# A change to a kernel

A Trainium2 kernel in Tile. Each change is traced through the code before it is run; then its result is given, and at the end why.

## The inputs

From the reference program:

~~~python
D_MODEL = 1024
BATCH = 1
SEQ = 512
DEPTH = 1
D_FF = 2816
HEAD_DIM = 64
NSA_HEADS = 8
NSA_KV_GROUPS = 2
NSA_HPG = NSA_HEADS // NSA_KV_GROUPS
CMP_BLOCK = 32
CMP_STRIDE = 16
CMP_HIDDEN = 256
SEL_BLOCK = 64
SEL_TOP_N = 16
SEL_Q_BLOCK = 64
WINDOW = 512
WIN_Q_BLOCK = 128
FOX_HEADS = 8
FOX_Q_BLOCK = 128
MEM_LEN = 256
MEM_HEADS = 4
MEM_HEAD_DIM = D_MODEL // MEM_HEADS
NUM_BUCKETS = 32
MAX_DISTANCE = 128
RMS_EPS = 1e-6
NEG_INF = -1e30
FORCE_BONUS = 1e4
NSA_Q = NSA_HEADS * HEAD_DIM
NSA_KV = NSA_KV_GROUPS * HEAD_DIM
FOX_W = FOX_HEADS * HEAD_DIM
IN_SPLITS = (NSA_Q, NSA_KV, NSA_KV, NSA_KV, NSA_KV, NSA_KV, NSA_KV, 3 * NSA_HEADS,
             FOX_W, FOX_W, FOX_W, FOX_HEADS, D_MODEL, D_MODEL)
IN_WIDTH = NSA_Q + 6 * NSA_KV + 3 * NSA_HEADS + 3 * FOX_W + FOX_HEADS + 2 * D_MODEL
DEPTH_2 = 2
N_HEADS = 16
N_KV_HEADS = 4
GROUP = N_HEADS // N_KV_HEADS
ATTN_WIDTH = N_HEADS * HEAD_DIM
KV_WIDTH = N_KV_HEADS * HEAD_DIM
WINDOW_2 = 128
BLOCK = 128
def setup_inputs(seed=0):
    out = dict(first_inputs(seed))
    for name, value in second_inputs(seed + 1).items():
        if name != "x":
            out[name + "_2"] = value
    return out
def setup_inputs(seed=0):
    import zlib
    import numpy as np
    out = dict(_drawn_inputs(seed))
    spreads = {}
    factors = {'ffn1_norm': 6.493,
     'mix_norm': 6.283,
     'cmp_pos_k': 5.714,
     'mem_q_norm': 8.0,
     'mem_kv_norm': 8.0,
     'ffn2_norm': 7.308,
     'norm_g_2': 2.905,
     'attn_sinks_2': 8.0}
    for name, (base, spread) in spreads.items():
        noise = np.random.default_rng([zlib.crc32(name.encode()), seed]).standard_normal(out[name].shape)
        drawn = base * np.exp(spread * noise) if base else spread * noise
        out[name] = __import__('jax').numpy.asarray(drawn.astype(out[name].dtype))
    for name, factor in factors.items():
        out[name] = (out[name] * factor).astype(out[name].dtype)
    return out
~~~

## The kernel

This version passes the check below. Parts that the changes do not touch are left out, as marked.

~~~python
import math
from contextlib import ExitStack
import numpy as np
import concourse.bass as bass
import concourse.tile as tile
from concourse import mybir
from concourse._compat import with_exitstack
F32 = mybir.dt.float32
F32R = mybir.dt.float32r
BF16 = mybir.dt.bfloat16
AF = mybir.ActivationFunctionType
OP = mybir.AluOpType
AX = mybir.AxisListType
P = 128
S = 512
DM = 1024
KD = DM // P
FF = 2816
NF = FF // P
HD = 64
ML = 256
# ... lines 22 to 32 left out
def tile_net(ctx: ExitStack, tc: tile.TileContext, A: dict, out: bass.AP):
    nc = tc.nc
    ctx.enter_context(tc.manual_schedule(engines={mybir.EngineType.PE}))
    pool = ctx.enter_context(tc.tile_pool(name="keep", bufs=1))
    wp = ctx.enter_context(tc.tile_pool(name="w", bufs=3))
    tp = ctx.enter_context(tc.tile_pool(name="tmp", bufs=2))
# ... lines 39 to 41 left out
    def nm(s):
        uid[0] += 1
        return f"{s}_{uid[0]}"
    def area(name, side="left"):
        return tc.tile_pool(name=nm(name), bufs=1, side=side, reuse_waits="tile")
    def bank(tag):
        return ps.tile([P, 512], F32, tag=tag, bufs=2, name=nm(tag))
    def mmb():
        return bank("mm")
    def scb():
        return bank("sc")
    def trb():
        return bank("tr")
    def pvb():
        return bank("pv")
    def tmp(dt=F32):
        return tp.tile([P, S], dt, tag="t", bufs=5, name=nm("t"))
    def small(w, tag):
        return tp.tile([P, w], F32, tag=tag, bufs=4, name=nm(tag))
    def copy(o, i, scale=1.0):
        return nc.scalar.activation(o, i, AF.Copy, scale=scale)
    def low(o, i, h, eng=None):
        (eng or nc.vector).tensor_sub(o, i, h.bitcast(F32))
    def split(oh, ol, t, scale=None):
        if scale is None:
            copy(oh, t)
            low(ol, t, oh)
        else:
            copy(oh, t, scale)
            nc.vector.scalar_tensor_tensor(ol, t, scale, oh.bitcast(F32),
                                           op0=OP.mult, op1=OP.subtract)
# ... lines 73 to 85 left out
    def weights(src, n=DM, out=None, cuts=1):
        raw = wp.tile([P, DM], F32, tag="wr", name=nm("wr"))
        hi, lo = out or (wp.tile([P, DM], F32R, tag="wh", name=nm("wh")),
                         wp.tile([P, DM], F32R, tag="wl", name=nm("wl")))
        for z in range(cuts):
            c = slice(n * z // cuts, n * (z + 1) // cuts)
            nc.sync.dma_start(raw[:, c], src[:, c])
            last_high[0] = copy(hi[:, c], raw[:, c])
            low(lo[:, c], raw[:, c], hi[:, c])
        return hi, lo
    def three(o, sh, sl, mh, ml, start, stop):
        nc.tensor.matmul(o, sh, mh, start=start, stop=False)
        nc.tensor.matmul(o, sh, ml, start=False, stop=False)
        nc.tensor.matmul(o, sl, mh, start=False, stop=stop)
    def gemm_steps(o, src, kts, mh, ml, m=P, ws=None):
        base = 0
        while base < kts:
            n = min(KD, kts - base)
            hi, lo = ws or weights(src[:, base * m : (base + n) * m], n * m)
            ws = None
            for k in range(n):
                c = slice(k * m, (k + 1) * m)
                three(o, hi[:, c], lo[:, c], mh[base + k], ml[base + k],
                      base + k == 0, base + k == kts - 1)
                yield
            base += n
    def gemm(*args, **kw):
        for _ in gemm_steps(*args, **kw):
            pass
    def drain(steps):
        for _ in steps:
            pass
    def advance(steps, n):
        for _ in range(n):
            next(steps)
    class Backlog:
        def __init__(self):
            self.jobs = []
        def add(self, steps, n):
            self.jobs.append([steps, n])
            return self.jobs[-1]
        def left(self):
            return sum(j[1] for j in self.jobs)
        def fill(self, n):
            while n > 0 and self.jobs:
                job = self.jobs[0]
# ... lines 132 to 135 left out
                if job[1] == 0:
                    for _ in job[0]:
                        pass
                    self.jobs.pop(0)
        def need(self, job):
            while job in self.jobs:
                self.fill(1)
    class Unit:
        def __init__(self, scores, turns, products, needs=(), later=0):
            self.scores, self.turns, self.products = scores, turns, products
            self.needs, self.later = needs, later
    def run(units, backlog, tail=6, lag=2, look=2, hold=1):
        slots = sum(len(u.scores) for u in units) + tail
        at = 0
        starts = []
        for u in units:
            starts.append((at, u))
            at += len(u.scores)
        turns = []
        products = []
        slot = 0
        rate = 0.0
        def one_slot(score):
# ... lines 159 to 162 left out
            rate += backlog.left() / max(1, slots - slot)
            half = 2 * int(rate) // 3
            backlog.fill(half)
            if score:
                score()
            if turns and turns[0][0] <= slot:
                _, t, p = turns.pop(0)
                t()
                if p:
                    products.append((slot + hold, p))
            backlog.fill(int(rate) - half)
            rate -= int(rate)
            if products and products[0][0] <= slot:
                products.pop(0)[1]()
        for u in units:
# ... lines 178 to 180 left out
            for t, p in zip(u.turns, u.products):
                turns.append((slot + lag + u.later - 1, t, p))
        while turns or products:
            one_slot(None)
            slot += 1
    def square_in(acc, t, first, last=False, scale=1.0):
        n = t.shape[-1]
        if first:
            nc.scalar.activation(acc, t, AF.Square, scale=scale)
        else:
            q = tmp()
            nc.scalar.activation(q[:, :n], t, AF.Square, scale=scale)
            (nc.vector if last else nc.gpsimd).tensor_add(acc, acc, q[:, :n])
    def rstd_from(v, r):
        n = v.shape[-1]
        lg = tmp()
        nc.scalar.activation(lg[:, :n], v, AF.Ln)
        refined(lg[:, :n], v, r)
    def refined(lg, v, r):
        n = v.shape[-1]
        r0 = tmp()
        nc.scalar.activation(r0[:, :n], lg, AF.Exp, scale=-0.5)
        q = tmp()
        nc.vector.tensor_mul(q[:, :n], r0[:, :n], r0[:, :n])
        nc.vector.scalar_tensor_tensor(q[:, :n], q[:, :n], -0.5, v, op0=OP.mult, op1=OP.mult)
        nc.vector.scalar_tensor_tensor(r, q[:, :n], 1.5, r0[:, :n], op0=OP.add, op1=OP.mult)
    def pieces(acc):
        n = acc.shape[-1]
        ah = tmp(F32R)[:, :n]
        al = tmp(F32R)[:, :n]
        split(ah, al, acc)
        return ah, al
    def total(acc):
# ... lines 214 to 217 left out
        b = scb()
# ... lines 219 to 221 left out
    def rstd(acc, r):
        b = total(acc)
        n = b.shape[-1]
        v = tmp()
        nc.vector.tensor_scalar(v[:, :n], b, 1.0 / DM, EPS, op0=OP.mult, op1=OP.add)
        rstd_from(v[:, :n], r)
    def new_acc():
        return tp.tile([P, S], F32, tag="acc", bufs=2, name=nm("acc"))
    def new_rstd():
        return tp.tile([P, S], F32, tag="rstd", bufs=3, name=nm("rstd"))
    def prep_tile(k, t, gain_col, acc):
        split(xh[k], xl[k], t, gain_col)
        square_in(acc, t, k == 0, k == KD - 1)
    cur = [A["xT"]]
    def residual(body, next_tile):
        nacc = new_acc()
        nxt = dr.tile([DM, S], F32, name=nm("xd"))
        for m in range(KD):
            t = tp.tile([P, S], F32, tag="xs", bufs=3, name=nm("xs"))
            nc.sync.dma_start(t, cur[0][P * m : P * (m + 1), :])
            body(m, t)
            next_tile(m, t, nacc)
            nc.scalar.dma_start(nxt[P * m : P * (m + 1), :], t)
        cur[0] = nxt
        return nacc
    def out_project(src, yh, yl, next_tile, scale=None):
        def body(m, t):
            b = mmb()
            gemm(b, src[m], len(yh), yh, yl)
            if scale is not None:
                nc.vector.scalar_tensor_tensor(t, t, scale[0](m), scale[1], op0=OP.mult,
                                               op1=OP.mult)
            nc.vector.tensor_add(t, t, b)
        return residual(body, next_tile)
    def columns(r, col, n):
        b = trb()
# ... lines 258 to 261 left out
    def token_major_steps(src, col, toks, sh, sl, dst, before=None, early=False):
        banks = [pvb() for _ in range(toks // 2)]
        for q in range(2):
            hi, lo = weights(src[q])
            if before and early and q:
                before()
            for t in range(toks):
                b = banks[t // 2][:, 256 * (t % 2) : 256 * (t % 2) + 256]
                tk = slice(t * P, (t + 1) * P)
                for k4 in range(4):
                    k = 4 * q + k4
                    c = slice(k4 * 256, k4 * 256 + 256)
                    first = k == 0 and t % 2 == 0
                    last = k == KD - 1 and t % 2 == 1
                    mm = nc.tensor.matmul
                    mm(b, sh[k][:, tk], hi[:, c], start=first, stop=False, skip_group_check=True)
                    mm(b, sh[k][:, tk], lo[:, c], start=False, stop=False, skip_group_check=True)
                    mm(b, sl[k][:, tk], hi[:, c], start=False, stop=last, skip_group_check=True)
                    yield
                if q and t % 2:
                    if before and not early and t == 1:
                        before()
                    for z in (t - 1, t):
                        dst(z, banks[z // 2][:, 256 * (z % 2) : 256 * (z % 2) + 256],
                            col[:, z : z + 1])
    def token_major(*args):
        for _ in token_major_steps(*args):
            pass
    def store_v(vt, heads):
        def dst(t, b, col):
            split(vt[:, t, heads[0] : heads[1], 0, :], vt[:, t, heads[0] : heads[1], 1, :],
                  b.rearrange("p (h d) -> p h d", d=HD), col)
# ... lines 294 to 321 stand in the diff
                        for steps in both:
                            advance(steps, 1)
                    for steps in both:
                        drain(steps)
                    held.append((f, pg, pu))
                    continue
                steps = gemm_steps(pg, wgu[f, 0], KD, xh, xl)
                if f == hold:
                    advance(steps, 4)
                    rstd(acc, r)
                    for h in held:
                        up_gate(*h)
                drain(steps)
# ... lines 335 to 351 stand in the diff
            def go():
                if i == 0:
                    st["p"] = pp.tile([P, 1280], F32, tag="P", bufs=2, name=nm("P"))
                    st["nmx"] = small(4, "nmx")
                    st["sm"] = small(4, "sm")
                q, kd, kl = qk()
                pr, nmx, sm = st["p"], st["nmx"], st["sm"]
                n = P * (i + 1)
                b = scb()
                c = slice(P * i, P * (i + 1))
                nc.tensor.matmul(b[:, :n], q[:, c], kd[:, :n], start=True, stop=False)
                nc.tensor.matmul(b[:, :n], q[:, c], kl[:, :n], start=False, stop=not diag)
                if diag:
                    nc.tensor.matmul(b[:, P * i : n], ident_bf, cmask_bf, start=False, stop=True)
                sc = pp.tile([P, S], F32, tag="S", bufs=2, name=nm("S"))
                nc.vector.tensor_tensor_reduce(
                    out=sc[:, :n], in0=b[:, :n], in1=bias(i), op0=OP.add, op1=OP.min,
# ... lines 369 to 372 left out
                if i % 2:
                    g = slice(i - 1, i + 1)
# ... lines 375 to 377 left out
                    for z in (i - 1, i):
                        w = pr[:, OFF[z] : OFF[z] + P * (z + 1)]
                        nc.gpsimd.tensor_scalar(w, w, sm[:, z : z + 1], 1.0, op0=OP.mult,
                                                op1=OP.mult)
            return go
        def turn(j):
            def go():
                pr = st["p"]
                b = trb()
# ... lines 387 to 390 left out
                ph = pp.tile([P, S], F32R, tag="ph", bufs=3, name=nm("ph"))
                pl = tp.tile([P, S], F32R, tag="xs", bufs=3, name=nm("pl"))
                split(ph[:, :n], pl[:, :n], b[:, :n])
                st[j] = ph[:, :n], pl[:, :n]
            return go
        def product(j):
            def go():
                acc_b = open_acc() if j == 0 else open_acc.bank[0]
                ph, pl = st[j]
                nc.tensor.matmul(acc_b[:, P * j :], v(j), ph, start=first and j == 0, stop=False)
                nc.tensor.matmul(acc_b[:, P * j :], v(j), pl, start=False,
                                 stop=last and j == NQ - 1)
                if j == NQ - 1 and close_acc:
                    close_acc(acc_b)
            return go
        n4 = range(NQ)
        return Unit([score(i) for i in n4], [turn(j) for j in n4], [product(j) for j in n4], needs)
    class Accumulator:
        def __init__(self, lead=None):
            self.bank = [None]
            self.lead = lead
        def __call__(self):
            if self.bank[0] is None:
                self.bank[0] = pvb()
                if self.lead:
                    self.lead(self.bank[0])
            return self.bank[0]
    def fold(acc_b, o, e):
# ... lines 419 to 436 stand in the diff
        nc.sync.dma_start(rep, rb.unsqueeze(1).to_broadcast([8, P, 640]))
    def forget(gf, bfc):
        fx = tmp()
        nc.vector.tensor_scalar(fx[0:8, :], gf[0:8, :], bfc, None, op0=OP.add)
        ab = tmp()
        nc.scalar.activation(ab[0:8, :], fx[0:8, :], AF.Abs)
        nc.scalar.activation(ab[0:8, :], ab[0:8, :], AF.Exp, scale=-1.0)
        nc.scalar.activation(ab[0:8, :], ab[0:8, :], AF.Ln, bias=ones[0:8, 0:1])
        nc.vector.scalar_tensor_tensor(fx[0:8, :], fx[0:8, :], 0.0, ab[0:8, :],
                                       op0=OP.min, op1=OP.subtract)
        on8 = tmp()
        nc.vector.memset(on8[0:8, :], 1.0)
        cs = tmp()
        nc.vector.tensor_tensor_scan(cs[0:8, :], on8[0:8, :], fx[0:8, :], 0.0,
                                     op0=OP.mult, op1=OP.add)
        nc.vector.tensor_scalar(cs[0:8, :], cs[0:8, :], -1.0, None, op0=OP.mult)
        cdram = dr.tile([8, S], F32, name="cdram")
        nc.sync.dma_start(cdram, cs[0:8, :])
        return cdram
    def blocks(cp, t, which):
        pos = cp.tile([P, 2, 16], F32, name=nm("pos"))
        nc.sync.dma_start(pos, A["cpos"][which])
        st = cp.tile([P, DM], F32, name=nm("st"))
# ... lines 460 to 462 left out
        for par in range(2):
            for g in range(2):
                for hf in range(2):
                    nc.gpsimd.tensor_tensor(
# ... lines 467 to 470 left out
                        op=OP.add)
        return st
    def compress_steps(mp, sb, which, kch, kcl, vcb, tails):
        b = mmb()
        for q in range(4):
            hi, lo = weights(A["cw1"][which, q])
            for k in range(4):
                c = slice(P * k, P * k + P)
                d = slice(256 * k, 256 * k + 256)
                nc.tensor.matmul(b[:, :256], sb[q][:, c], hi[:, d], start=q + k == 0, stop=False)
                nc.tensor.matmul(b[:, :256], sb[q][:, c], lo[:, d], start=False, stop=q + k == 6)
# ... lines 482 to 484 left out
        cub = tmp()[0:64, :256]
        copy(cub, b[64:128, :256])
        nc.vector.tensor_add(u, b[0:64, :256], cub)
        nc.vector.tensor_mul(cub, u, u)
        nc.vector.tensor_scalar(cub, cub, 0.044715, 1.0, op0=OP.mult, op1=OP.add)
        nc.vector.tensor_mul(cub, cub, u)
        nc.scalar.activation(cub, cub, AF.Tanh, scale=math.sqrt(2.0 / math.pi))
        nc.vector.scalar_tensor_tensor(u, cub, 1.0, u, op0=OP.add, op1=OP.mult)
        def head():
            bt = trb()
# ... lines 495 to 497 left out
            nc.vector.tensor_scalar(hT[:, :P], bt[:, :P], 0.5, None, op0=OP.mult)
            nc.sync.dma_start(w2[:, : 256 - P * which], A["cw2v" if which else "cw2k"])
        def tail():
            b2 = trb()
            if which == 0:
# ... lines 503 to 505 left out
                for g in range(2):
                    rw = slice(64 * g, 64 * g + 64)
                    c = slice(32 * g, 32 * g + 32)
                    copy(kch[:, g, g, :], b2[:, c])
                    low(kcl[rw, g, g, :], b2[rw, c], kch[rw, g, g, :])
            else:
# ... lines 512 to 514 left out
                for g in range(2):
                    rw = slice(32 * g, 32 * g + 32)
                    up = slice(64 + 32 * g, 64 + 32 * g + 32)
                    split(vcb[rw, g, 0, :], vcb[rw, g, 1, :], b2[rw, :64])
                    copy(vcb[up, g, :, :], vcb[rw, g, :, :].bitcast(F32))
        hw = mp.tile([P, S], F32, tag=("on0", "yf5")[which], name=nm("hw"))
        hT, w2 = hw[:, :P], hw[:, P : P + 256]
        tails.extend((head, tail))
    def mixer(acc, rep, next_tile, aside):
        with area("mix") as mp:
            ofh = [mp.tile([P, S], F32R, tag=f"of{k}", name=nm("ofh")) for k in range(4)]
            ofl = [mp.tile([P, S], F32R, tag=f"of{4 + k}", name=nm("ofl")) for k in range(4)]
            spare = [[(tp if t == "acc" else mp).tile([P, S], F32R, tag=t, bufs=1 + (t == "acc"),
# ... lines 528 to 544 left out
            def project_steps(slot, scale, form, *out):
                b = mmb()
                yield from gemm_steps(b, A["mfm"][slot], KD, xh, xl)
                t = tmp()
                if scale is None:
                    nc.vector.tensor_mul(t, b, r)
                else:
                    nc.vector.scalar_tensor_tensor(t, b, scale, r, op0=OP.mult, op1=OP.mult)
                form(*out, t)
            def gate_steps(slot, t):
                b = mmb()
                yield from gemm_steps(b, A["mfm"][slot], KD, xh, xl)
                nc.vector.tensor_mul(t, b, r)
                nc.scalar.activation(t, t, AF.Tanh, scale=0.5)
            def up_steps(t, src, oh, ol):
                b = mmb()
                yield from gemm_steps(b, src, 4, oh, ol)
                nc.vector.scalar_tensor_tensor(t, t, 1.0, b, op0=OP.add, op1=OP.mult)
# ... lines 563 to 565 left out
            def mixed(*jobs):
                for _ in range(KD):
                    for j in jobs:
                        next(j)
                        yield
                for j in jobs:
# ... lines 572 to 576 left out
            with area("fox") as fp:
                vf = fp.tile([P, NQ, 8, 2, HD], F32R, name="vf")
                with area("cmp") as cp:
                    bb = []
                    for which in range(2):
                        bb.append(mmb())
                        steps = gemm_steps(bb[which], A["mfm"][8 + which], KD, xh, xl)
                        if which == 1:
                            advance(steps, 4)
                            rstd(acc, r)
                        each(steps)
                    bg = trb()
                    raw = wp.tile([P, DM], F32, tag="wr", name=nm("wr"))
                    nc.sync.dma_start(raw[:, :256], A["mgf"])
                    wg = wp.tile([P, DM], F32R, tag="wh", name=nm("wh"))[:, :512]
                    wv = wg.rearrange("p (k z c) -> p k z c", z=2, c=32)
                    split(wv[:, :, 0, :], wv[:, :, 1, :],
                          raw[:, :256].rearrange("p (k c) -> p k c", c=32))
                    for k in range(KD):
                        c = slice(64 * k, 64 * k + 64)
                        nc.tensor.matmul(bg[0:64, :], wg[:, c], xh[k], start=k == 0, stop=False)
                        nc.tensor.matmul(bg[0:64, :], wg[:, c], xl[k], start=False,
                                         stop=k == KD - 1)
                    gf = tmp()
                    copy(gf[0:32, :], bg[32:64, :])
                    nc.vector.tensor_add(gf[0:32, :], bg[0:32, :], gf[0:32, :])
                    nc.vector.tensor_mul(gf[0:32, :], gf[0:32, :], r[0:32, :])
                    steps = token_major_steps(A["mvf"][0], rcol, NQ, xh, xl, store_v(vf, (0, 4)),
# ... lines 605 to 608 left out
                    for which in range(2):
                        t = tmp()
                        nc.vector.tensor_mul(t, bb[which], r)
                        sts.append(blocks(cp, t, which))
                    bt = trb()
# ... lines 614 to 618 left out
                    nc.vector.tensor_scalar(gates, gates, 0.5, 0.5, op0=OP.mult, op1=OP.add)
                    each(token_major_steps(A["mvf"][1], rcol, NQ, xh, xl, store_v(vf, (4, 8))))
                    for st, parts in zip(sts, spare):
                        for q in range(4):
                            t = st[:, 256 * q : 256 * q + 256].rearrange("p (k c) -> p k c", c=64)
                            hl = parts[q].rearrange("p (k z c) -> p k z c", z=2, c=64)
                            tc.keep_in_program_order(
                                nc.scalar.activation(hl[:, :, 0, :], t, AF.Copy))
                            low(hl[:, :, 1, :], t, hl[:, :, 0, :])
                with area("foxq") as xp, area("att") as ap:
# ... lines 629 to 668 left out
            with area("nsa") as np_, area("att") as ap:
                on += [mp.tile([P, S], F32, tag=f"on{k}", name=nm("on")) for k in range(4)]
# ... lines 671 to 675 left out
                def side_steps(m):
                    sgs.append(mp.tile([P, S], F32, tag=f"of{m}", name=nm("sg")))
# ... lines 678 to 723 left out
    def fox_units(p, xp, ap, qk, vf, ofh, ofl, needs):
        res = {}
        units = []
        for e in range(2):
            h = 2 * p + e
            def close(acc_b, e=e):
                if e == 0:
                    res["o"] = xp.tile([P, S], F32, tag="o", bufs=1, name=nm("o"))
                fold(acc_b, res["o"], e)
                if e == 1:
                    split(ofh[p], ofl[p], res["o"])
# ... lines 735 to 755 left out
    def nsa_units(np_, ap, p, st, ks, vsw, kch, kcl, vcb, gates, valid, o, needs):
# ... lines 757 to 799 left out
        for e in range(2):
            h = 4 * e + p
            def lead(acc_b, e=e):
                vc = pair_cols(vcb[:, e])
                nc.tensor.matmul(acc_b, vc, st["ph"], start=True, stop=False)
# ... lines 805 to 813 left out
    def mem_tokens(late):
        kp = late.enter_context(area("memkv", "right"))
        mh = [kp.tile([P, ML], F32R, name=nm("mh")) for _ in range(KD)]
        ml = [kp.tile([P, ML], F32R, name=nm("ml")) for _ in range(KD)]
# ... lines 818 to 834 left out
    def mem_attention(acc, mem, late, next_tile):
        mh, ml, mr, mcol = mem
        with area("mem") as mp:
# ... lines 838 to 854 left out
            with area("memq") as mq:
                oh = [mq.tile([P, S], F32R, name=nm("oh")) for _ in range(KD)]
# ... lines 857 to 859 left out
                def query_steps(h, k, qk, mid=None):
                    hi, lo = (mq.tile([P, S], F32R, tag=f"q{k}{z}", bufs=2, name=nm("q"))
# ... lines 862 to 889 left out
    def mem_unit(mp, h, qk, kh, kl, vh, vl, oh, ol, needs):
        st = {}
# ... lines 892 to 920 left out
        def turn(j):
            def go():
# ... lines 923 to 926 left out
                ph = mp.tile([P, S], F32R, tag="ph", bufs=2, name=nm("ph"))
                pl = mp.tile([P, S], F32R, tag="pl", bufs=2, name=nm("pl"))
# ... lines 929 to 943 left out
    def attn2(acc1, accg, next_tile):
        with area("swa") as mp:
# ... lines 946 to 954 left out
            r1 = new_rstd()
# ... lines 956 to 1004 left out
            late = []
            for m in range(KD):
                t2, j4 = divmod(m, 4)
# ... lines 1008 to 1017 left out
                for e in range(2):
                    kv = 2 * t2 + e
                    hq = kv * 4 + j4
                    def close(acc_b, e=e, m=m, st=st):
                        if e == 0:
                            st["t"] = mp.tile([P, S], F32, tag="o", bufs=4, name=nm("o"))
                        fold(acc_b, st["t"], e)
                        if e == 1:
                            st["o"] = st["t"]
                            combine(m, st)
# ... lines 1028 to 1039 left out
    def swa_unit(mp, qs, kd, kl, e, band, nsk, v, close, needs):
        st = {}
        def score(i2):
            def go():
# ... lines 1044 to 1050 left out
                for z in range(2):
                    i = 2 * i2 + z
                    lo = 0 if i else P
# ... lines 1054 to 1058 left out
                for z in range(2):
                    i = 2 * i2 + z
                    lo = 0 if i else P
# ... lines 1062 to 1074 left out
                for z in range(2):
                    i = 2 * i2 + z
                    lo = 0 if i else P
# ... lines 1078 to 1080 left out
        def turn(j2):
            def go():
# ... lines 1083 to 1085 left out
                for z in range(2):
                    j = 2 * j2 + z
                    for i in range(j, min(j + 2, NQ)):
                        src = pr[:, i, P:] if i == j else pr[:, i, :P]
                        c = 256 * z + P * (i - j)
                        nc.tensor.transpose(b[:, c : c + P], src, ident)
                ph = mp.tile([P, S], F32R, tag="ph", bufs=3, name=nm("ph"))
                pl = mp.tile([P, S], F32R, tag="pl", bufs=3, name=nm("pl"))
# ... lines 1094 to 1096 left out
        def product(j2):
            def go():
# ... lines 1099 to 1101 left out
                for z in range(2):
                    j = 2 * j2 + z
                    w = min(256, S - P * j)
                    for s, src in enumerate(st[j2]):
                        nc.tensor.matmul(acc_b[:, P * j : P * j + w], v(j),
                                         src[:, 256 * z : 256 * z + w],
                                         start=j == 0 and s == 0, stop=j == 3 and s == 1,
                                         skip_group_check=True)
                if j2 == 1:
                    close(acc_b)
            return go
        return Unit([score(0), score(1)], [turn(0), turn(1)], [product(0), product(1)], needs)
    def pool_layer(acc):
        with area("pool") as mp:
            yh = [mp.tile([P, S], F32R, name=nm("yh")) for _ in range(KD)]
            yl = [mp.tile([P, S], F32R, name=nm("yl")) for _ in range(KD)]
            with area("mixes") as up:
                rc = up.tile([P, 4, 16], F32, name="rc")
                nc.sync.dma_start(rc, A["c_rcount"])
                r = new_rstd()
                ws = []
                for g in range(4):
                    windows(up, g, r, rc, acc, yh, yl, ws)
            final(yh, yl, ws)
    def windows(up, g, r, rc, acc, yh, yl, ws):
        w = 2 << g
        ph = []
        pl = []
        zt = []
        bb = []
        for k in range(2):
            bb.append(mmb())
            steps = gemm_steps(bb[k], A["pin"][2 * g + k], KD, xh, xl)
            if g == 0 and k == 1:
                advance(steps, 4)
                rstd(acc, r)
            for _ in steps:
                pass
        for k in range(2):
            u = up.tile([P, S], F32, tag="u", bufs=2, name=nm("u"))
            nc.vector.tensor_mul(u, bb[k], r)
            c = u
            step = 1
            while step < w:
                nx = tmp()
# ... lines 1147 to 1150 left out
            p = up.tile([P, S], F32, tag="p", bufs=2, name=nm("p"))
            nc.vector.scalar_tensor_tensor(p[:, w:], c[:, w:], 1.0 / w, u[:, w:], op0=OP.mult,
# ... lines 1153 to 1155 left out
            ph.append(up.tile([P, S], F32R, tag=f"ph{k}", bufs=2, name=nm("ph")))
            pl.append(up.tile([P, S], F32R, tag=f"pl{k}", bufs=2, name=nm("pl")))
            split(ph[k], pl[k], p)
        for k in range(2):
            b = trb()
            gemm(b, A["pin"][8 + 2 * g + k], KD, xh, xl)
            z = up.tile([P, S], F32, tag=f"z{k}", bufs=2, name=nm("z"))
            nc.vector.tensor_mul(z, b, r)
            nc.scalar.activation(z, z, AF.Silu)
            zt.append(z)
        hi, lo = weights(A["pmix"][g], 512)
        if g == 3:
            ws += [weights(A["pout"][m]) for m in range(3)]
        for m in range(2):
            b = pvb()
            for k in range(2):
                c = slice((2 * m + k) * P, (2 * m + k + 1) * P)
                three(b, hi[:, c], lo[:, c], ph[k], pl[k], k == 0, k == 1)
            t = tmp()
            nc.vector.scalar_tensor_tensor(t, b, gcol("pscale", 2 * g + m), zt[m], op0=OP.mult,
                                           op1=OP.mult)
            split(yh[2 * g + m], yl[2 * g + m], t)
    def final(yh, yl, ws):
        with area("out") as op:
            for m in range(3, KD):
                ws.append(weights(A["pout"][m], out=(op.tile([P, DM], F32R, name=nm("oh")),
                                                     op.tile([P, DM], F32R, name=nm("ol")))))
            eps = op.tile([P, 1], F32, name="eps")
            nc.vector.memset(eps, EPS)
            def scaled(hf, r, xg, t7=None):
                tk = slice(256 * hf, 256 * hf + 256)
                for j in range(4):
                    for z in range(2):
                        m = 2 * j + z
                        if t7 is not None and m == KD - 1:
                            nc.vector.scalar_tensor_tensor(xg[j][:, z, :], t7, gcol("final2", m),
                                                           r, op0=OP.mult, op1=OP.mult)
# ... lines 1193 to 1197 left out
            for hf in range(2):
                tk = slice(256 * hf, 256 * hf + 256)
                ys = [y[:, tk] for y in yh], [y[:, tk] for y in yl]
                xg = []
                acc = new_acc()[:, :256]
                lead = []
                if hf == 0:
                    lead = [(mmb()[:, :256], m) for m in range(2)]
                    lead = [(b, gemm_steps(b, A["pout"][m], KD, *ys, ws=ws[m])) for b, m in lead]
                    for _, steps in lead:
                        advance(steps, KD - 2)
                for m in range(KD):
                    t = tp.tile([P, 256], F32, tag="xs", bufs=3, name=nm("xs"))
                    nc.sync.dma_start(t, cur[0][P * m : P * (m + 1), tk])
                    if m < len(lead):
                        b, steps = lead[m]
                    else:
                        b = mmb()[:, :256]
                        steps = gemm_steps(b, A["pout"][m], KD, *ys, ws=ws[m])
                    if hf == 1 and m == KD - 1:
                        advance(steps, KD - 2)
                        sb = scb()[:, :256]
# ... lines 1220 to 1223 left out
                    if hf == 1 and m == KD - 1:
                        q = tmp()[:, :256]
# ... lines 1226 to 1229 left out
                    if m % 2 == 0:
                        xg.append(op.tile([P, 2, 256], F32, tag=f"xg{m // 2}", bufs=1 + (m < 4),
                                          name=nm("xg")))
                    copy(xg[m // 2][:, m % 2, :], t, gcol("final2", m))
                    if hf == 1 and m == 2:
                        r = new_rstd()[:, :256]
                        rstd(first, r)
                        scaled(0, r, xg0)
                if hf == 0:
                    first, xg0 = pieces(acc), xg
            lg = tmp()[:, :256]
            nc.scalar.activation(lg, sb, AF.Ln, scale=1.0 / DM, bias=eps)
            v = tmp()[:, :256]
            nc.vector.tensor_scalar(v, sb, 1.0 / DM, EPS, op0=OP.mult, op1=OP.add)
# ... lines 1244 to 1246 left out
    xh = [pool.tile([P, S], F32R, name=f"xh{k}") for k in range(KD)]
    xl = [pool.tile([P, S], F32R, name=f"xl{k}") for k in range(KD)]
    gains = pool.tile([P, len(GAINS) * KD + KD], F32, name="gains")
    nc.scalar.dma_start(gains[:, : len(GAINS) * KD], A["gains"])
    def gcol(n, k):
        c = GAINS.index(n) * KD + k
        return gains[:, c : c + 1]
# ... lines 1254 to 1257 left out
    copy(ones_r, ones)
    ident_bf = pool.tile([P, P], BF16, name="ident_bf")
    cmask_bf = pool.tile([P, P], BF16, name="cmask_bf")
    begun = ExitStack()
    xp0 = begun.enter_context(area("x0", "right"))
    with area("w0") as wp0:
        warm = wp0.tile([P, S], BF16, name="warm")
        nc.vector.memset(warm, 0.0)
        wb = pvb()
        for _ in range(WARM):
            nc.tensor.matmul(wb, warm[:, :P], warm, start=True, stop=True)
        x0 = [xp0.tile([P, S], F32, name=f"x0{k}") for k in range(KD)]
        raw = [wp0.tile([P, DM], F32, name=f"w0{i}") for i in range(2)]
        ws = [(wp.tile([P, DM], F32R, tag="wh", name=nm("wh")),
               wp.tile([P, DM], F32R, tag="wl", name=nm("wl"))) for _ in range(2)]
        keep = tc.keep_in_program_order
        def begin(hi, lo, raw, src, gain=1.0):
            keep(nc.sync.dma_start(raw, src))
            last = keep(copy(hi, raw, gain))
            keep(nc.vector.scalar_tensor_tensor(lo, raw, gain, hi.bitcast(F32), op0=OP.mult,
                                                op1=OP.subtract))
            return last
        def token_tile(k):
            return begin(xh[k], xl[k], x0[k], A["xT"][P * k : P * (k + 1), :], gcol("ffn1", k))
        cuts = [slice(0, 256), slice(256, 512), slice(512, 1024)]
        token_tile(0)
        for z, c in enumerate(cuts):
            for i in range(2):
                begin(ws[i][0][:, c], ws[i][1][:, c], raw[i][:, c], A["f1gu"][0, i][:, c])
            for k in ((1,), (2, 3), (4, 5, 6, 7))[z]:
                token_tile(k)
    c0 = len(GAINS) * KD
    nc.vector.tensor_mul(gains[:, c0:], gains[:, GAINS.index("final") * KD :][:, :KD],
                         gains[:, GAINS.index("attn") * KD :][:, :KD])
    rep = dr.tile([8, P, 640], F32, name="rep")
    def first_acc(behind):
        acc = new_acc()
        with tc.issue_after(behind.ins):
            for k in range(KD):
                square_in(acc, x0[k], k == 0, True)
        begun.close()
        nc.sync.dma_start(ident, A["c_ident"])
        nc.vector.tensor_copy(ident_bf, ident)
        cm = tmp()
        nc.sync.dma_start(cm[:, :P], A["c_causal"])
# ... lines 1303 to 1309 stand in the diff
        acc = mem_attention(acc, next(tokens), late,
                            lambda m, t, a: prep_tile(m, t, gcol("ffn2", m), a))
    accg = []
    def prep_two(m, t, a):
        if m == 0:
            accg.append(new_acc())
# ... lines 1316 to 1322 stand in the diff
    k, n = w.shape
    return w.reshape(k // P, P, n // m, m).transpose(2, 1, 0, 3).reshape(n // m, P, (k // P) * m)
def _halves(w):
    k, n = w.shape
    return w.reshape(2, 4, P, n).transpose(0, 2, 1, 3).reshape(2, P, 4 * n)
def _bucket(dist):
    n = np.maximum(dist, 0)
    exact = 16
    nf = np.maximum(n, 1).astype(np.float32)
    large = exact + (np.log(nf / np.float32(exact)) / np.float32(math.log(128 / exact))
                     * np.float32(16)).astype(np.int32)
    large = np.minimum(large, 31)
    return np.where(n < exact, n, large)
def _constants():
    c = {}
    i = np.arange(P)
    c["c_ident"] = np.eye(P, dtype=np.float32)
# ... lines 1340 to 1346 left out
    c["c_onehot"] = (np.arange(33)[:, None] == row[None, :]).astype(np.float32)
# ... lines 1348 to 1351 left out
def _layout(a):
# ... lines 1353 to 1359 left out
    for f, n in (("f1", "ffn1"), ("f2", "ffn2")):
# ... lines 1361 to 1375 left out
    for n in ("cmp_pos_k", "cmp_pos_v"):
        q = a[n][0].reshape(16, 2, HD).transpose(2, 1, 0)
        pos.append(np.concatenate([q, q], axis=0))
    d["cpos"] = np.stack(pos)
    d["cw1"] = np.stack([
        a[n][0].reshape(4, 4, P, 256).transpose(0, 2, 1, 3).reshape(4, P, DM)
# ... lines 1382 to 1389 left out
    d["mk"] = _tiles(a["mem_w_kv"][0][:, :DM])
    d["mv"] = np.stack([_halves(a["mem_w_kv"][0][:, DM + 256 * c : DM + 256 * c + 256])
# ... lines 1392 to 1407 left out
def kernel(**inputs):
# ... lines 1409 to 1413 left out
    for name, v in d.items():
        arrays[f"in_{name}_dram"] = v
        args[name] = nc.dram_tensor(f"in_{name}_dram", v.shape, mybir.dt.from_np(v.dtype),
                                    kind="ExternalInput").ap()
    out = nc.dram_tensor("out_0_dram", (DM, S), F32, kind="ExternalOutput").ap()
# ... lines 1419 to 1423 left out
~~~

## The check

Each version is built for the chip and then run in the instruction-level simulator with its race detector on. The run must end, and the outputs must be finite and agree with the reference within bounds. A version can fail by a data race, a semaphore race, a deadlock, NaN or inf, wrong values, a read of memory that it has not written, or a refusal by the build. The simulator fills memory that was never written with NaN and refuses most reads of bytes that still belong to an earlier tile. Tile gives a tile its slot at its first write; tiles of one tag take their slots in the order in which the code first writes them, while other ready work may be reordered; a deadlock over slots is found when the kernel is built.

## Change 1, to the kernel above

~~~diff
--- before.py
+++ after.py
@@ -294,28 +294,124 @@
         return dst
     def pair_cols(t):
         return t.rearrange("p a d -> p (a d)")
-    def ffn(wgu, wd, acc, next_tile, ws=(), aside=None):
-        with area("ffn") as fp:
-            hh = [fp.tile([P, S], F32R, name=nm("hh")) for _ in range(NF)]
-            hl = [fp.tile([P, S], F32R, name=nm("hl")) for _ in range(NF)]
+    def products(jobs):
+        for o, (hi, lo), at, forms, start, stop in jobs:
+            for k in range(4):
+                c = slice(at + k * P, at + (k + 1) * P)
+                mh, ml = forms(k)
+                for z, (w, x) in enumerate(((hi, mh), (hi, ml), (lo, mh))):
+                    nc.tensor.matmul(o, w[:, c], x, start=start and k + z == 0,
+                                     stop=stop and k == 3 and z == 2, skip_group_check=True)
+    class Halves:
+        def __init__(self, up, gain):
+            self.t = {n: [[up.tile([P, 256], F32R, name=nm(n)) for _ in range(2)]
+                          for _ in range(4)] for n in ("t3", "t2", "t4")}
+            self.first = [up.tile([P, 256], F32, name=nm("t1")) for _ in range(4)]
+            for k in range(4):
+                ab = []
+                for m in (k, k + 4):
+                    x = tp.tile([P, S], F32, tag="xs", bufs=3, name=nm("xs"))
+                    nc.sync.dma_start(x, cur[0][P * m : P * (m + 1), :])
+                    copy(x, x, gcol(gain, m))
+                    ab.append(x)
+                a, b = ab
+                one, two = slice(0, 256), slice(256, 512)
+                u, v = self.first[k], tmp()
+                t = tmp()
+                nc.vector.tensor_sub(u, a[:, one], a[:, two])
+                nc.vector.tensor_sub(v[:, one], a[:, two], b[:, two])
+                nc.vector.tensor_add(t[:, one], b[:, two], u)
+                nc.vector.tensor_sub(v[:, two], b[:, one], t[:, one])
+                split(*self.t["t3"][k], v[:, one])
+                split(*self.t["t2"][k], t[:, one])
+                split(*self.t["t4"][k], v[:, two])
+        def finish(self):
+            for k in range(4):
+                split(xh[k][:, 256:], xl[k][:, 256:], self.first[k])
+        def raw(self, j, l):
+            c = slice(256 * l, 256 * l + 256)
+            return lambda k: (xh[4 * j + k][:, c], xl[4 * j + k][:, c])
+        def __getitem__(self, n):
+            return self.raw(0, 1) if n == "t1" else lambda k: self.t[n][k]
+    def seven(up, rp, src, f, x, ba, bb):
+        wide = lambda n, tag, bufs: up.tile([P, DM], F32R, tag=tag, bufs=bufs, name=nm(n))
+        r1 = wp.tile([P, DM], F32, tag="wr", name=nm("wr"))
+        r2 = rp.tile([P, DM], F32, tag="r2", bufs=2, name=nm("r2"))
+        nc.sync.dma_start(r1, src[f])
+        nc.sync.dma_start(r2, src[f + 1])
+        one, two = slice(0, 512), slice(512, 1024)
+        w1 = [wp.tile([P, DM], F32R, tag=n, name=nm(n)) for n in ("wh", "wl")]
+        w22 = [up.tile([P, 512], F32R, tag=n, bufs=2, name=nm(n)) for n in ("h22", "l22")]
+        for (hi, lo), raw, w in ((w1, r1, src[f]), (w22, r2[:, two], src[f + 1][:, two])):
+            copy(hi, raw)
+            copy(lo, raw, -1.0)
+            nc.gpsimd.dma_start(lo, w, accum_op=OP.add)
+        nc.vector.tensor_add(r2[:, two], r2[:, one], r2[:, two])
+        nc.vector.tensor_add(r2[:, one], r2[:, one], r1[:, one])
+        nc.vector.tensor_add(r1[:, one], r1[:, one], r2[:, two])
+        nc.vector.tensor_add(r1[:, two], r1[:, two], r1[:, one])
+        p12 = [wp.tile([P, DM], F32R, tag=n, name=nm(n)) for n in ("wh", "wl")]
+        p34 = [up.tile([P, DM], F32R, tag=n, bufs=2, name=nm(n)) for n in ("ph", "pl")]
+        split(*p12, r2)
+        split(*p34, r1)
+        left, right = slice(0, 256), slice(256, 512)
+        products([(ba[:, left], w1, 0, x.raw(0, 0), True, False),
+                  (ba[:, right], p12, 0, x["t3"], False, True)])
+        ea = tmp()
+        copy(ea, ba)
+        products([(bb[:, left], p34, 0, x["t2"], True, False),
+                  (bb[:, right], p12, 512, x["t1"], False, True)])
+        ut = tmp()
+        nc.vector.tensor_sub(ut, ea, bb)
+        products([(ba[:, left], w1, 512, x.raw(1, 0), False, False),
+                  (ba[:, right], w22, 0, x["t4"], False, True),
+                  (bb[:, right], p34, 512, x.raw(1, 1), False, True)])
+        return ut
+    def four(ba, bb, ut, o1, o2):
+        left, right = slice(0, 256), slice(256, 512)
+        nc.vector.tensor_add(o1[:, right], bb[:, right], ut[:, left])
+        nc.vector.tensor_sub(o2[:, left], ba[:, right], ut[:, left])
+        nc.vector.tensor_sub(o2[:, right], ut[:, right], ut[:, left])
+    def ffn(wgu, wd, acc, next_tile, gain, ws=(), aside=None):
+        lead = 4
+        half = (lead + NF) // 2
+        left, right = slice(0, 256), slice(256, 512)
+        hold = 2 if ws else 1
+        extra = aside() if aside else iter(())
+        hx, hh, hl = {}, [], []
+        def halves(pl, fs):
+            for f in fs:
+                h, l = (pl.tile([P, S], F32R, name=nm("h")) for _ in range(2))
+                split(h, l, hx[f])
+                hh.append(h)
+                hl.append(l)
+        with area("late") as lp:
+            first = [[lp.tile([P, S], F32R, name=nm("h")) for _ in range(2)]
+                     for _ in range(1, lead)]
             r = new_rstd()
+            first.insert(0, [tp.tile([P, S], F32R, tag="rstd", bufs=3, name=nm("h"))
+                             for _ in range(2)])
+            ahead = ExitStack()
+            for f in range(half, NF):
+                hx[f] = lp.tile([P, S], F32, name=nm("hx"))
+            ap = ahead.enter_context(area("ahead"))
+            for f in range(lead, half):
+                hx[f] = ap.tile([P, S], F32, name=nm("hx"))
             def up_gate(f, pg, pu):
                 a = tmp()
                 nc.vector.tensor_mul(a, pg, r)
                 nc.scalar.activation(a, a, AF.Silu)
                 h = tmp()
                 nc.vector.tensor_mul(h, a, pu)
-                split(hh[f], hl[f], h)
-            extra = aside(fp) if aside else iter(())
+                split(*first[f], h)
+                hh.append(first[f][0])
+                hl.append(first[f][1])
+            forms = ExitStack()
             held = []
-            hold = 2 if ws else 1
-            for f in range(NF):
-                if f in (NF - 4, NF - 2):
+            for f in range(lead):
+                if f in (2, 3):
                     next(extra, None)
-                if f < 2:
-                    pg, pu = mmb(), trb()
-                else:
-                    pg, pu = (pvb(), pvb()) if f == hold else (mmb(), trb())
+                pg, pu = (pvb(), pvb()) if f == hold == 2 else (mmb(), trb())
                 if ws and f == 0:
                     both = [gemm_steps(b, None, KD, xh, xl, ws=w) for b, w in zip((pg, pu), ws)]
                     for _ in range(KD):
@@ -335,17 +431,59 @@
                 gemm(pu, wgu[f, 1], KD, xh, xl)
                 if f < hold:
                     held.append((f, pg, pu))
+                else:
+                    up_gate(f, pg, pu)
+                if f == 1:
                     if ws:
                         acc = acc(last_high[0])
-                else:
-                    up_gate(f, pg, pu)
-            def body(m, t):
-                pd = mmb()
-                gemm(pd, wd[m], NF, hh, hl)
-                u = tmp()
-                nc.vector.scalar_tensor_tensor(u, pd, 0.5, r, op0=OP.mult, op1=OP.mult)
-                nc.vector.tensor_add(t, t, u)
-            return residual(body, next_tile)
+                    rp = forms.enter_context(area("raw", "right"))
+                    up = forms.enter_context(area("up", "right"))
+                    x = Halves(up, gain)
+            x.finish()
+            for f in range(lead, NF, 2):
+                ba, bb = mmb(), trb()
+                ut = seven(up, rp, wgu[:, 0], f, x, ba, bb)
+                g1, g2 = (tp.tile([P, S], F32, tag="xs", bufs=3, name=nm("g")) for _ in range(2))
+                nc.vector.tensor_mul(g1[:, left], ba[:, left], r[:, left])
+                four(ba, bb, ut, g1, g2)
+                nc.vector.tensor_mul(g1[:, right], g1[:, right], r[:, right])
+                nc.vector.tensor_mul(g2, g2, r)
+                nc.scalar.activation(g1, g1, AF.Silu)
+                nc.scalar.activation(g2, g2, AF.Silu)
+                ba, bb = scb(), pvb()
+                ut = seven(up, rp, wgu[:, 1], f, x, ba, bb)
+                h1, h2 = hx[f], hx[f + 1]
+                nc.vector.tensor_mul(h1[:, left], ba[:, left], g1[:, left])
+                four(ba, bb, ut, h1, h2)
+                nc.vector.tensor_mul(h1[:, right], h1[:, right], g1[:, right])
+                nc.vector.tensor_mul(h2, h2, g2)
+            forms.close()
+            with area("one", "right") as p1:
+                halves(p1, range(lead, half))
+                ahead.close()
+                p2 = ahead.enter_context(area("two"))
+                halves(p2, range(half, NF))
+                two = []
+                def body(m, t):
+                    if m == 0:
+                        two.extend(mmb() for _ in range(2))
+                        steps = [gemm_steps(b, wd[z], NF, hh, hl) for z, b in enumerate(two)]
+                        for n in (4, 4, KD, NF - 2 * KD):
+                            for st in steps:
+                                advance(st, n)
+                        for st in steps:
+                            drain(st)
+                    if m < 2:
+                        pd = two[m]
+                    else:
+                        pd = mmb()
+                        gemm(pd, wd[m], NF, hh, hl)
+                    u = tmp()
+                    nc.vector.scalar_tensor_tensor(u, pd, 0.5, r, op0=OP.mult, op1=OP.mult)
+                    nc.vector.tensor_add(t, t, u)
+                nacc = residual(body, next_tile)
+                ahead.close()
+            return nacc
     def causal_unit(pp, qk, bias, diag, coef, v, first, last, open_acc, close_acc, needs=()):
         st = {}
         def score(i):
@@ -419,18 +557,18 @@
         t = tmp()
         copy(t[0:64, :], acc_b[64:128, :])
         nc.vector.tensor_add(o[64 * e : 64 * e + 64, :], acc_b[0:64, :], t[0:64, :])
-    def bias_rows(fp):
-        tbl = fp.tile([33, 8], F32, name="tbl")
+    def bias_rows():
+        tbl = tp.tile([33, 8], F32, tag="tbl", bufs=1, name="tbl")
         nc.vector.memset(tbl[32:33, :], NEG)
         nc.sync.dma_start(tbl[0:32, :], A["rel"])
-        hot = fp.tile([33, 640], F32, name="hot")
-        nc.sync.dma_start(hot, A["c_onehot"])
+        hot = [new_acc()[:33, :320] for _ in range(2)]
+        for z in range(2):
+            nc.sync.dma_start(hot[z], A["c_onehot"][:, 320 * z : 320 * z + 320])
         yield
         rb = dr.tile([8, 640], F32, name="rb")
         for z in range(2):
-            oh = hot[:, 320 * z : 320 * z + 320]
             b = scb()
-            nc.tensor.matmul(b[0:8, :320], tbl, oh, start=True, stop=True)
+            nc.tensor.matmul(b[0:8, :320], tbl, hot[z], start=True, stop=True)
             sb = tmp()
             nc.vector.tensor_copy(sb[0:8, :320], b[0:8, :320])
             nc.sync.dma_start(rb[:, 320 * z : 320 * z + 320], sb[0:8, :320])
@@ -1303,7 +1441,7 @@
         nc.vector.tensor_copy(cmask_bf, cm[:, :P])
         return acc
     acc = ffn(A["f1gu"], A["f1d"], first_acc,
-              lambda m, t, a: prep_tile(m, t, gcol("mix", m), a), ws=ws, aside=bias_rows)
+              lambda m, t, a: prep_tile(m, t, gcol("mix", m), a), "ffn1", ws=ws, aside=bias_rows)
     with ExitStack() as late:
         tokens = mem_tokens(late)
         acc = mixer(acc, rep, lambda m, t, a: prep_tile(m, t, gcol("memq", m), a), tokens)
@@ -1316,7 +1454,7 @@
         split(xh[m], xl[m], t, gains[:, c0 + m : c0 + m + 1])
         square_in(a, t, m == 0, m == KD - 1)
         square_in(accg[0], t, m == 0, m == KD - 1, gcol("final", m))
-    acc = ffn(A["f2gu"], A["f2d"], acc, prep_two)
+    acc = ffn(A["f2gu"], A["f2d"], acc, prep_two, "ffn2")
     acc = attn2(acc, accg[0], lambda m, t, a: prep_tile(m, t, gcol("pool", m), a))
     pool_layer(acc)
 def _tiles(w, m=P):
~~~

### Trace

1. Hunks in order, no judgement yet.
- `products`: a matmul loop writing PSUM column halves, three passes (hi·hi, hi·lo, lo·hi) over 4 K tiles.
- `Halves`: 12 pairs of [128,256] F32R tiles (t3, t2, t4) and 4 F32 tiles (t1); loads `cur[0]` through tag "xs"; `finish` overwrites `xh[k][:, 256:]` and `xl[k][:, 256:]` for k 0..3.
- `seven`: raw weights in "wr" and "r2", splits in "wh", "wl", "h22", "l22", "ph", "pl"; accumulating DMAs from gpsimd; two banks; returns `ut`.
- `four`: three output quarters.
- `ffn`: f 0..3 directly, f 4..21 in pairs through `seven`; `hx` tiles in areas "late" and "ahead"; splits in "one" and "two"; down projection leads with two mm banks.
- `bias_rows`: table in tag "tbl", one-hot in two "acc" tiles.
- Call sites: gain names "ffn1", "ffn2".

2. `products` flags. In `seven`, `ba[:, left]` has start=True and clears the bank's bits; `ba[:, right]` starts without it, so it overwrites where bits are clear. The later call on `ba` uses start False on both halves: bits are now set, so it adds. The bank `bb` goes the same way: left opens, right overwrites, then `raw(1, 1)` adds to the right. The Trainium skill states exactly this idiom for disjoint columns in one bank. Sound.

3. Reading a bank in mid-group: `copy(ea, ba)` sits between the two calls on `ba`. Does a following matmul collide? The PE matmuls into `ba` come later in program order and touch a tile that the copy reads, so they carry a tracked dependency. The skill allows a synchronised read of a partial sum.

4. Weight forms in `seven`. Name W11, W12 the halves of `r1` (tile f) and W21, W22 those of `r2` (tile f+1). Four adds in order:
- `r2[:, two]` = W21+W22 = A
- `r2[:, one]` = W21+W11 = B
- `r1[:, one]` = W11+A = C
- `r1[:, two]` = W12+C = D
So p12 = (B, A) and p34 = (C, D). `w1` is copied from `r1` before the adds overwrite it, and the lows come from DRAM: `copy(lo, raw, -1.0)` then `accum_op=OP.add` gives w − round(w). Accumulate and cast are both SWDGE features and gpsimd issues them. The copy and the DMA share `lo`, which orders them.

5. Token forms in `Halves`. Name a1, a2 the 256-column halves of tile k, b1, b2 those of tile k+4, both with the gain applied. The code gives:
- `tensor_sub(u, a[:, one], a[:, two])`: t1 = a1−a2
- `tensor_sub(v[:, one], a[:, two], b[:, two])`: t3 = a2−b2
- `tensor_add(t[:, one], b[:, one], u)`: t2 = b1+a1−a2
- `tensor_sub(v[:, two], b[:, one], t[:, one])`: t4 = b1−t2 = a2−a1
Here t4 is simply −t1. Is that what the combination needs?

6. Combine, first trip f=4. Banks before `ut`: ba left W11·a1, ba right B·t3; bb left C·t2, bb right A·t1. `ut` left = W11·a1 − C·t2; right = B·t3 − A·t1. Then ba left gains W12·b1, ba right gains W22·t4, bb right gains D·b2 (`raw(1, 1)`, tiles 4..7, not touched by `finish`).
- Output (f, left) = W11·a1+W12·b1. Correct.
- `o1[:, right]` = A·t1 + D·b2 + W11·a1 − C·t2. With C = W11+A and D = W12+C, the needed value W11·a2+W12·b2 appears only if t2 = b2+t1. With the code's t2 = b1+t1 there remains an extra C·(b2−b1).
- `o2[:, right]` = B·t3 − A·t1 − W11·a1 + C·t2. With t2 = b2+t1 this is W21·a2+W22·b2; with the code's t2 an extra C·(b1−b2) remains.
- `o2[:, left]` = B·t3 + W22·t4 − W11·a1 + C·t2. The code yields W11·(b1−b2) + W21·(a1+b1−b2) + W22·b1, against W21·a1+W22·b1.

7. Could a sign or layout choice absorb this? The layout lines are left out, but f 0..3 use the same `wgu` through `gemm` with `xh[k]`, so the halves are the plain K tiles. The residue (W11+W21+W22)(b1−b2) is a difference of unrelated token halves and does not vanish. The same holds at a middle trip f=12 and the last f=20, for both gate and up: three of four quarters of 18 of 22 hidden tiles are wrong, in both ffn calls.

8. `finish`. f 0..3 read full `xh` in `gemm`; `x.finish()` comes after them and its writes wait on those reads. `x["t1"]` is `raw(0, 1)`, the overwritten half. `raw(0, 0)` keeps a1. Consistent.

9. `bias_rows` with "acc" at 2 slots: at f=2 `next(extra)` writes two hot tiles while `acc` is still needed by `rstd(acc, r)` shortly after. The second hot DMA must await that release. Does PE wait on it first? The hot matmul comes at f=3, after `rstd` in PE order; other engines may reorder ready work. No cycle.

10. "rstd" at 3 slots holds r and the two forms of f=0: 3 of 3. "xs" at 3: two loads per k in `Halves`, then g1 and g2 per pair. All are released by reads that precede the next need. "wh"/"wl" take two per `seven` of 3.

11. Space. At the peak, late 12+18, ahead 18, up 24+4+8+16, raw 8: 108 KiB, with kept forms 32, "w" 36, and "tmp" 26 plus small tiles. About 204 KiB against about 208 usable. The exact sum needs left-out lines (small tags, gains list), so it cannot be formed to the byte; the terms shown fit.

12. Down projection: `two` takes both mm banks; advances 4+4+8+6 = 22 = NF. `hh` has 4+9+9 = 22 entries in order f. `ahead.close()` precedes "two" and follows the splits of f 4..12 that read "ahead". Closed.

13. Weighing. No printed line shows a refusal, race or slot cycle; the tight SBUF total and the accumulating F32R DMA are the remaining risks of an earlier stop. Certain on every schedule is the t2/t4 form built from `b[:, one]`, which gives finite but wrong hidden values in most of both ffn layers. The forecast is wrong values.

Verdict before the run: it gives wrong values (chance of passing: 3 in 100).

### Result

The version passed the check.

## Why change 1 passed

A near version deadlocked:

~~~text
DeadlockException: Deadlock detected!
Tile acc_49_325 (needed by I-326, InstActivation from kernel.py::189) is waiting for a slot of tag 'acc' of pool 'tmp' (bufs=2); all of that tag's slots are held by acc_39_259, acc_40_260.
Tile xs_93_409 (needed by I-410, InstDMACopy from kernel.py::314) is waiting for a slot of tag 'xs' of pool 'tmp' (bufs=3); all of that tag's slots are held by xs_88_388, xs_89_391, xs_92_406.
Tile t_55_342 (needed by I-343, InstActivation from kernel.py::192) is waiting for a slot of tag 't' of pool 'tmp' (bufs=5); all of that tag's slots are held by t_50_327, t_51_330, t_52_333, t_53_336, t_54_339.
[cut]
~~~

From that version to this one:

~~~diff
--- before.py
+++ after.py
@@ -410,5 +410,5 @@
             held = []
             for f in range(lead):
-                if f in (1, 3):
+                if f in (2, 3):
                     next(extra, None)
                 pg, pu = (pvb(), pvb()) if f == hold == 2 else (mmb(), trb())
~~~

The easiest place to break is tag `acc`, which has 2 slots. `bias_rows` now takes both for `hot`, and `first_acc` needs one for the sum of squares.

The line `if f in (2, 3):` keeps this right. `acc = acc(last_high[0])` runs at the end of trip f = 1, so the sum is written first and holds a slot. One `hot` half gets the other slot; the second half waits until `rstd(acc, r)` at f = 2 has used the sum. The `hot` matmuls come at f = 3, later in PE's manual order, so nothing waits backwards.

The near version had `if f in (1, 3):`. There both `hot` halves came first: `acc_39_259` and `acc_40_260` in the message, since the code makes no other `acc` tile before the sum. `acc_49_325` then waits for a slot freed only by the f = 3 matmuls, which stand on PE behind the `rstd` matmuls that need that sum. The full `t` and `xs` tags are likely the jam behind it. The deciding rule, slots taken at first write in code order, is the one stated with the check; the message names the holders. The earlier kernel gave `hot` its own tile in area "ffn".

The arithmetic is the seven-product scheme, exact apart from rounding.

On a chip. No chip run of this version is shown, and a pass in the simulator leaves that open.

The trace in hindsight. Step 5 went wrong. It took t2 as b1+a1−a2, but the pass requires t2 = b2+a1−a2, that is `nc.vector.tensor_add(t[:, one], b[:, two], u)`. Then t4 = b1−t2 is b1−b2−a1+a2, not −t1. Step 5's own remark that t4 is "simply −t1" was the warning: a third set of split tiles would then be pointless.

Step 6 wrote down the needed t2 = b2+t1 and stopped at the mismatch instead of rereading the line. With t2 = b2+t1:
- `o1[:, right]` gives W11·a2+W12·b2.
- `o2[:, left]` gives W21·a1+W22·b1, using the right t4.
- `o2[:, right]` gives W21·a2+W22·b2.

Steps 7 and 13 fall with it.

Step 9 reached the real risk and closed it correctly, though it did not quote `if f in (2, 3):` or ask what f = 1 would do. The terms of step 11 recount to 108 + 32 + 36 + 26 = 202 KiB before small tiles.

To carry over. When a tile moves into a tag shared with another tile, write out the order of first writes and compare it with the engine order of the reads that free each slot. When derived algebra misses by one operand, reread the source line before calling the values wrong.
